# A change to a kernel

A Trainium2 kernel in raw Bass. Each change is traced through the code before it is run; then its result is given, and at the end why.

## The inputs

From the reference program:

~~~python
D_MODEL = 1024
BATCH = 1
SEQ = 256
DEPTH = 2
DEC_BATCH = 8
DEC_SEQ = 1
PAST_LEN = 2048
PAGE_SIZE = 128
HEAD_SIZE = 64
N_HEADS = D_MODEL // HEAD_SIZE
DECAY_LORA = 64
AAA_LORA = 64
GATE_LORA = 128
CONV_WIDTH = 31
D_FF = ((8 * D_MODEL // 3 + 127) // 128) * 128
N_EXPERTS = 8
TOP_K = 2
D_FF_EXPERT = D_FF // 2
N_RWKV = (DEPTH + 1) // 2
N_CONV = DEPTH // 2
RMS_EPS = 1e-6
LN_EPS = 1e-5
GN_EPS = 64e-5
kernel_name = "rwkv7_conformer_conv_hybrid_adaln_step"
~~~

The reference program's inputs, by name, type and shape:

~~~text
x_prompt: float32 [1, 256, 1024]
x_sample: float32 [8, 1, 1024]
state_wkv: float32 [1, 8, 16, 64, 64]
state_shift: float32 [1, 8, 1024]
state_conv: float32 [1, 8, 30, 1024]
c_prompt: float32 [1, 1024]
c_sample: float32 [8, 1024]
ada_w: float32 [2, 1024, 6144]
ada_b: float32 [2, 6144]
norm_mix_g: float32 [2, 1024]
norm_ffn_g: float32 [2, 1024]
rw_mu: float32 [1, 6, 1024]
rw_wr: float32 [1, 1024, 1024]
rw_wk: float32 [1, 1024, 1024]
rw_wv: float32 [1, 1024, 1024]
rw_wo: float32 [1, 1024, 1024]
rw_w0: float32 [1, 1024]
rw_w1: float32 [1, 1024, 64]
rw_w2: float32 [1, 64, 1024]
rw_a0: float32 [1, 1024]
rw_a1: float32 [1, 1024, 64]
rw_a2: float32 [1, 64, 1024]
rw_g1: float32 [1, 1024, 128]
rw_g2: float32 [1, 128, 1024]
rw_kk: float32 [1, 1024]
rw_ka: float32 [1, 1024]
rw_rk: float32 [1, 16, 64]
rw_lnx_g: float32 [1, 1024]
rw_lnx_b: float32 [1, 1024]
cv_pw1_w: float32 [1, 1024, 2048]
cv_pw1_b: float32 [1, 2048]
cv_dw_w: float32 [1, 31, 1024]
cv_dw_b: float32 [1, 1024]
cv_ln_g: float32 [1, 1024]
cv_ln_b: float32 [1, 1024]
cv_pw2_w: float32 [1, 1024, 1024]
cv_pw2_b: float32 [1, 1024]
ffn_w1: float32 [1, 1024, 2816]
ffn_w3: float32 [1, 1024, 2816]
ffn_w2: float32 [1, 2816, 1024]
moe_router_w: float32 [1, 1024, 8]
moe_router_b: float32 [1, 8]
moe_w1: float32 [1, 8, 1024, 1408]
moe_w3: float32 [1, 8, 1024, 1408]
moe_w2: float32 [1, 8, 1408, 1024]
final_g: float32 [1024]
final_ada_w: float32 [1024, 2048]
final_ada_b: float32 [2048]
~~~

## The kernel

This version passes the check below. Parts that the changes do not touch are left out, as marked.

~~~python
from contextlib import ExitStack
import concourse.bass as bass
from concourse import mybir
F32 = mybir.dt.float32
I32 = mybir.dt.int32
ALU = mybir.AluOpType
ACT = mybir.ActivationFunctionType
AX = mybir.AxisListType.X
D = 1024
NB = D // 128
SEQ = 256
NS = 8
T = SEQ + NS
NC = 1 + NS
C = 64
NCH = SEQ // C
# ... lines 17 to 38 left out
    for n, key in enumerate([("ada", n) for n in range(12)] + [("rkv", n) for n in range(12)]
                            + [("ada", n) for n in range(12, 56)] + [("g2", 0)] + [("wo", n) for n in range(4)]):
# ... lines 41 to 44 left out
    for n, key in enumerate(then):
# ... lines 46 to 50 left out
def build(nc, io):
    ctx = ExitStack()
    with ctx:
        arena = ctx.enter_context(nc.sbuf_tensor("arena", [128, 53184], F32))
        top = [0]
        def at(off, *shape):
            n = 1
            for s in shape:
                n *= s
            v = arena[:, off:off + n]
            if len(shape) == 2:
                v = v.rearrange("p (a b) -> p a b", a=shape[0])
            if len(shape) == 3:
                v = v.rearrange("p (a b c) -> p a b c", a=shape[0], b=shape[1])
            return v
# ... lines 66 to 76 left out
        ident = keep(128)
        ones = keep(128)
        bdones = keep(128)
# ... lines 80 to 86 left out
        scr = keep(NB, T)
# ... lines 88 to 93 left out
        csil = keep(NB, 32)
        fold = keep(NC)
        tg = keep(T)
        arow = keep(2, 512)
        id64 = keep(C)
# ... lines 99 to 109 left out
        rt, vt, att, btt, ktt = (at(rw + 2112 * n, NB, T) for n in range(5))
        ck = rw + 5 * 2112
        assert ck + 2112 * 3 >= base + 12 * SLOT
        xx = at(ck, NB, T)
        xi = [at(ck + 2112 * (1 + n), NB, T) for n in range(2)]
        lw = at(ck + 2112 * 3, NB, T)
        cum = at(ck + 2112 * 4, NB, T)
        ex = at(ck + 2112 * 5, NB, T)
        tmp = at(ck + 2112 * 6, NB, T)
        lo1 = at(ck + 2112 * 7, NB, 256)
        lo2 = at(ck + 2112 * 7 + 2048, D)
        st = [at(ck + C * NB * n, NB, C) for n in range(26)]
        p_, pt_, m32, m64, pp_, ppt, p4_, p4t, tt_, ww_, xst, sast = st[:12]
        uu, nt, qbt, qkt, btm, ktm, vtm = (st[12 + 2 * n:14 + 2 * n] for n in range(7))
# ... lines 124 to 131 stand in the diff
        bonus = scr
        oo, scr2 = (at(ck + 2112 * n, NB, T) for n in (4, 5))
        gg = at(ck + C * NB * 26, NB, T)
        hsum = at(ck + C * NB * 26 + 2112, NB, 16)
        hrep = at(ck + C * NB * 26 + 2240, NB, 128)
        gsd = at(ck + C * NB * 26 + 3264, T)
        assert C * NB * 26 + 3264 + T <= 1024 * 18
# ... lines 139 to 178 left out
        mx = at(mt0 + 564, 6)
        silm = at(mt0 + 644, 2, CAP)
        iota_c = at(mt0 + 836, CAP)
# ... lines 182 to 191 stand in the diff
            scat_ev curr curg x_job diff ediff joblist y_out shift_o wkv_o conv_o shb_ready table dve_chain
            pool_chain""".split()
        sems = {name: ctx.enter_context(nc.semaphore(name)) for name in SEMS}
        S = sems.__getitem__
# ... lines 196 to 205 left out
        before = []
        for key, w, s in plan:
            used[s] += 1
            before.append(occupant.get(s))
            occupant[s] = key
            ring = ring1 if len(before) <= n_first else ring2
            piece_of[key] = (ring[s][:, 0:w], s, 16 * used[s])
# ... lines 213 to 239 stand in the diff
        def gbank(c, nm):
            k = GK[c, nm]
            return bank[2 + k % 4], k % 4, k // 4 + 1
        def gfree(c, nm):
            k = GK[c, nm] - 4
            if k < 0:
                return None
            c, nm = GORD[k]
# ... lines 248 to 254 stand in the diff
        def pbank(key):
            k = PK[key]
            return bank[k % 2], k % 2, k // 2 + 1
        def pwait_full(eng, key):
            eng.wait_ge(pfull[pbank(key)[1]], pbank(key)[2])
        def pwait_taken(eng, key):
            eng.wait_ge(pfree[pbank(key)[1]], pbank(key)[2])
        def consumed(eng, key):
            kind, n = key
            if kind == "ada":
                eng.wait_ge(S("ada_mm"), n + 1)
            elif kind == "rkv":
                pwait_full(eng, ("krv"[n // 4], 2 * (n % 4) + 1))
            elif kind in ("wo", "pw2"):
                pwait_full(eng, (kind, 2 * n + 1))
            elif kind == "g2":
                pwait_full(eng, ("g2", NB - 1))
# ... lines 272 to 275 left out
            elif kind == "down":
                pwait_full(eng, ("down", n // 2))
# ... lines 278 to 287 left out
        def _(sp):
            sp.dma_start(cin[:, :, :], io["c"]).then_inc(S("c_in"), 16)
            for n, (key, w, s) in enumerate(plan):
                if before[n]:
                    consumed(sp, before[n])
                if n == n_first:
                    sp.wait_ge(cfull[gbank(NCH - 1, "S")[1]], gbank(NCH - 1, "S")[2])
# ... lines 295 to 297 left out
                if n == 1:
                    sp.dma_start(par, io["par"]).then_inc(S("par_in"), 16)
                if n == 3:
                    sp.dma_start(x[:, :, :], io["x"]).then_inc(S("x_in"), 16)
                if n == 7:
                    sp.dma_start(shf[:, :, :], io["shift"]).then_inc(S("shift_in"), 16)
                    sp.dma_start(lo1[:, :, :], io["lo1"]).then_inc(S("lora_in"), 16)
                    sp.dma_start(lo2, io["lo2"]).then_inc(S("lora_in"), 16)
                if key == ("up", 8):
                    pwait_taken(sp, ("wo", NB - 1))
                    sp.dma_start(cbuf[:, :, 0:CW - 1], io["conv"]).then_inc(S("conv_in"), 16)
                    sp.dma_start(rwt[:, :, :], io["rw"]).then_inc(S("router_in"), 16)
                    sp.dma_start(rbr[0:1, :], io["rb"]).then_inc(S("router_in"), 16)
            last = {s: key for key, w, s in plan}
            sp.wait_ge(S("conv_mm"), NB - NV)
            for f in range(FE):
# ... lines 314 to 316 left out
                if (f + 1) * MSLOT > 12 * SLOT:
                    pwait_full(sp, ("pw2", NB - 1))
                    sp.wait_ge(S("conv_o"), 32)
                sp.dma_start(ring3[f], io["moe"][f]).then_inc(mslot_in[f], 16)
# ... lines 321 to 325 left out
            for j in range(1, NE):
                for f in range(FE):
                    sp.wait_ge(S("job"), (j - 1) * FE + f + 1)
                    sp.dma_start(ring3[f], io["moe"][j * FE + f]).then_inc(mslot_in[f], 16)
# ... lines 330 to 335 left out
            for n in range(NB):
                sp.wait_ge(S("hadd"), 4 * NB + n + 1)
                sp.wait_ge(S("hsamp"), 5)
                sp.dma_start(io["y"][:, n, :], scr[:, n, :]).then_inc(S("y_out"), 16)
# ... lines 340 to 342 left out
            sp.wait_ge(S("s_out"), 16 * NB)
            sp.wait_ge(S("conv_o"), 32)
        @block.tensor
        def _(pe):
# ... lines 347 to 350 left out
            def pstart(key):
                b, i, u = pbank(key)
                if u > 1:
                    pe.wait_ge(pfree[i], u - 1)
                return b
            def pdone(key, ins):
                ins.then_inc(pfull[pbank(key)[1]], 1)
            def folded(m):
                pe.wait_ge(S("ada_row"), m + 1)
                wait(pe, "ada_ev", m)
# ... lines 361 to 366 left out
                ins.then_inc(S("ada_tr"), 1)
            def ada(n):
                if n < 28:
                    wait(pe, "ada_row", n)
                    for p in range(2):
# ... lines 372 to 375 left out
                        ins.then_inc(S("ada_mm"), 1)
# ... lines 377 to 405 left out
            pe.wait_ge(S("csil"), 1)
            ada(0)
            pe.wait_ge(S("consts"), 1)
# ... lines 409 to 415 left out
            pe.wait_ge(S("lora_in"), 32)
            for q, (nm, lo, hi) in enumerate((("lw1", 0, 64), ("la1", 64, 128), ("lg1", 128, 256))):
# ... lines 418 to 422 left out
                pdone((nm, 0), ins)
            for q, nm in enumerate("wa"):
                pwait_taken(pe, (("lw1", 0), ("la1", 0))[q])
                for n in range(NB):
                    b = pstart((nm, n))
                    pdone((nm, n), pe.matmul(b[:, 0:T], lo2[64 * q:64 * q + 64, n * 128:(n + 1) * 128],
                                             ex[64 * q:64 * q + 64, 0, :], start=True, stop=True))
            pe.wait_ge(S("xi"), 4)
# ... lines 431 to 437 stand in the diff
            pe.wait_ge(S("xi"), 6)
            dense("v", lambda m: ("rkv", 8 + m), lambda k: xi[1][:, k, :], range(4))
            pe.wait_ge(S("rk_prod"), 1)
            heads_sum("bon", tmp)
            dense("v", lambda m: ("rkv", 8 + m), lambda k: xi[1][:, k, :], range(4, NB))
            NEED = {
                "P2": ("PT", "P"), "P2T": ("PT", "P"), "U2": ("U1", "P2"), "P4": ("P2", "P2T"), "P4T": ("P2", "P2T"),
                "U3": ("U2", "P4"), "P8": ("P4", "P4T"), "U4": ("U3", "P8"), "T4": ("U4",), "W": ("M32", "T4"),
                "U5": ("U4", "W"), "T5": ("U5",), "W2": ("M64", "T5"), "U6": ("U5", "W2"), "X": ("NT", "S0", "Vtm"),
                "SA": ("U6", "X"), "Y": ("SA", "QBT", "QKT", "Vtm"), "S": ("Btm", "Ktm", "SA", "Vtm")}
# ... lines 448 to 460 left out
            def prod(c, nm):
# ... lines 462 to 465 left out
                if (c, nm) == (0, "Vtm"):
                    pwait_taken(pe, ("v", NB - 1))
                    pwait_taken(pe, ("v", NB - 2))
                if (c, nm) == (0, "M"):
                    pe.wait_ge(S("e_S0"), 1)
                for o_ in NEED.get(nm, ()):
                    pe.wait_ge(S("e_" + o_), c + 1)
                turn = turned(c, nm)
                pairs = [] if turn is not None else tiles(c, nm)
                for hp in range(NB):
                    for q in range(2):
                        p = slice(64 * q, 64 * q + 64)
                        o = b[p, C * hp:C * hp + C]
                        if turn is not None:
                            ins = pe.matmul(o, turn[p, hp, :], ident[p, p], start=True, stop=True)
# ... lines 481 to 486 stand in the diff
                elif step[0] == "g2":
                    w = arrived(("g2", 0))
                    for n in range(NB):
                        b = pstart(("g2", n))
# ... lines 491 to 513 stand in the diff
            ins.then_inc(S("gn_sum"), 1)
            pe.wait_ge(S("gn_rstd"), 1)
            for n in range(NB):
                b = pstart(("gnb", n))
                pdone(("gnb", n), pe.matmul(b[:, 0:T], hrep[0:16, n, :], gsd[0:16, :], start=True, stop=True))
            dense("wo", lambda m: ("wo", m), lambda k: oo[:, k, :], ready=lambda k: pe.wait_ge(S("gn_out"), k + 1))
            channel_sum(scr, squares(2))
            def hidden(nm, keyf, count, taken, full, ready):
                for n in range(count):
                    b, b2 = pstart((nm, n)), bank[4 + n % 2]
                    wait(pe, taken, n - 1)
# ... lines 525 to 546 left out
            def taps(m):
                if m >= 2:
                    pe.wait_ge(S("conv_rot"), 2 * (m - 1))
                pwait_taken(pe, ("pw1", NV + m))
# ... lines 551 to 584 left out
            channel_sum(scr, lambda k: pe.wait_ge(S("ln_square"), k + 1))
            dense("pw2", lambda m: ("pw2", m), lambda k: zz[:, k, :], ready=lambda k: pe.wait_ge(S("z_ready"), k + 1))
            channel_sum(scr, squares(4))
            pe.wait_ge(S("router_in"), 32)
            ready = modulated(4)
            pwait_taken(pe, ("pw2", NB - 1))
            pwait_taken(pe, ("pw2", NB - 2))
# ... lines 592 to 696 left out
        def _(act):
            A = act.activation
            def taken(key, ins):
                ins.then_inc(pfree[pbank(key)[1]], 1)
            def pcopy(key, out, func=ACT.Copy, rows=128, cols=T, **kw):
                pwait_full(act, key)
                b = pbank(key)[0]
                taken(key, A(out, b[0:rows, 0:cols], func, **kw))
            def ada(n):
                if n >= 28:
                    return
                act.wait_ge(S("ada_mm"), 2 * n + 2)
                wait(act, "ada_tr", n - 1)
                A(arow[:, n % 2, :], bank[6][:, :], ACT.Copy).then_inc(S("ada_row"), 1)
# ... lines 711 to 721 left out
            def square(after):
                table(ACT.Sqrt)
                for k in range(NB):
                    if after:
                        pwait_taken(act, (after, k))
                    A(scr[:, k, :], x[:, k, :], ACT.Square).then_inc(S("square"), 1)
# ... lines 728 to 736 left out
            act.wait_ge(S("c_in"), 16)
            act.wait_ge(S("czero"), 1)
            A(csil[:, :, 0:NC], cin[:, :, :], ACT.Silu).then_inc(S("csil"), 1)
            hk = lambda k: h[:, k, 1:T + 1]
            ada(0)
            act.wait_ge(S("consts"), 1)
            ada(1)
            act.wait_ge(S("x_in"), 16)
# ... lines 745 to 752 left out
            act.dma_start(io["shift_out"], shb[:, :, :]).then_inc(S("shift_o"), 16)
            pcopy(("lw1", 0), ex[0:64, 0, :], ACT.Tanh, rows=64)
            pwait_full(act, ("la1", 0))
# ... lines 756 to 776 left out
            for n in range(4):
                pcopy(("v", n), vt[:, n, :])
            for n in range(NB):
                pcopy(("bon", n), scr[:, n, :])
            for n in range(4, NB):
                pcopy(("v", n), vt[:, n, :])
            COPY = {"P2": pp_, "P2T": ppt, "P4": p4_, "P4T": p4t, "P8": pp_, "Btm": btm, "Ktm": ktm, "Vtm": vtm,
                    "T4": tt_, "T5": tt_, "W": ww_, "W2": ww_, "X": xst, "SA": sast}
            for step in STEPS:
                if step[0] == "ada":
                    ada(step[1])
# ... lines 788 to 797 stand in the diff
                        b, i, u = gbank(c, nm)
                        act.wait_ge(cfull[i], u)
                        dst = yy[:, :, C * c:C * c + C] if nm == "Y" else COPY[nm]
                        dst = dst[c % 2] if isinstance(dst, list) else dst
                        A(dst[:, :, :], b.rearrange("p (a b) -> p a b", a=NB), ACT.Copy).then_inc(S("e_" + nm), 1)
            act.wait_ge(S("e_S0"), NCH + 1)
            act.dma_start(io["wkv_out"], s0st[:, :, :]).then_inc(S("wkv_o"), 16)
            table(ACT.Sqrt)
            for n in range(NB):
                pwait_taken(act, ("gnm", n))
                A(scr2[:, n, :], yy[:, n, :], ACT.Square).then_inc(S("gn_square"), 1)
            act.wait_ge(S("gn_sum"), 1)
            A(gsd[0:16, :], bank[6][0:16, 0:T], ACT.Sqrt, bias=eps[0:16, 1:2], scale=1.0 / C).then_inc(S("gn_root"), 1)
# ... lines 811 to 815 left out
            for n in range(NB):
                act.wait_ge(S("glu_mm"), n + 1)
                if n >= 2:
                    pwait_taken(act, ("pw1", n - 2))
                A(gl[:, n % 2, :], bank[4 + n % 2][:, 0:T], ACT.Sigmoid, bias=pc("pw1_b", NB + n))\
                    .then_inc(S("glu_gate"), 1)
            pwait_taken(act, ("pw1", NB - 1))
            act.dma_start(io["convp"], upad[:, :, SEQ:SEQ + CW - 1]).then_inc(S("conv_o"), 16)
            act.dma_start(io["convs"], cbuf[:, :, 1:CW]).then_inc(S("conv_o"), 16)
# ... lines 825 to 842 left out
            for n in range(NB):
                act.wait_ge(S("ln_centered"), n + 1)
                A(scr[:, n, :], zz[:, n, :], ACT.Square).then_inc(S("ln_square"), 1)
# ... lines 846 to 895 left out
        def _(dve):
            chain = [0]
            def link(ins):
                chain[0] += 1
                ins.then_inc(S("dve_chain"), 1)
                dve.wait_ge(S("dve_chain"), chain[0])
            TT, TS, STT = dve.tensor_tensor, dve.tensor_scalar, dve.scalar_tensor_tensor
            def bc(v, n):
                return v.unsqueeze(2).to_broadcast([v.shape[0], v.shape[1], n])
            def mid(v, n):
                return v.unsqueeze(1).to_broadcast([v.shape[0], n, v.shape[1]])
            def ada(n):
                if n:
                    m = n - 1
                    dve.wait_ge(S("ada_tr"), m + 1)
                    o = (m % 2) * 4 * NC
                    TT(mod[:, 4 * m:4 * m + 4, :], bank[7][:, o:o + 4 * NC].rearrange("p (a b) -> p a b", a=4),
                       bc(adab[:, 4 * m:4 * m + 4], NC), ALU.add).then_inc(S("ada_ev"), 1)
            adab = par[:, PCOL["ada_b"]:PCOL["ada_b"] + 112]
            def norm(i, shift, scale, g, dst, wide):
                dve.wait_ge(S("ada_ev"), 4 if i == 1 else 28)
# ... lines 917 to 940 left out
            def taken(key):
                return lambda ins: ins.then_inc(pfree[pbank(key)[1]], 1)
            dve.memset(csil[:, :, :], 0.0).then_inc(S("czero"), 1)
            dve.wait_ge(S("consts"), 1)
# ... lines 945 to 948 left out
            dve.wait_ge(S("par_in"), 16)
            for n in range(4):
                ada(n)
            dve.wait_ge(S("x_in"), 16)
# ... lines 953 to 957 left out
            dve.wait_ge(S("shift_in"), 16)
# ... lines 959 to 962 left out
            def mixture(q, m, after):
                if after:
                    pwait_full(dve, after)
                for k in range(NB):
                    ins = STT(xi[q % 2][:, k, :], xx[:, k, :], pc("mu", m * NB + k), h[:, k, 1:T + 1],
# ... lines 968 to 970 left out
            mixture(1, 4, None)
            ada(5)
# ... lines 973 to 979 stand in the diff
                ins = dve.tensor_tensor_scan(cum[:, n, :], scanm, lw[:, n, :], 0.0, ALU.mult, ALU.add)
            link(ins)
            TT(lw[:, :, :], cum[:, :, :], lw[:, :, :], ALU.subtract).then_inc(S("p1_ready"), 1)
            pwait_taken(dve, ("k", NB - 1))
            pwait_taken(dve, ("k", NB - 2))
            link(TT(btt[:, :, :], ktt[:, :, :], bc(pc("kk", 0, NB), T), ALU.mult))
            TT(scr[:, :, :], btt[:, :, :], btt[:, :, :], ALU.mult).then_inc(S("kk_sq"), 1)
# ... lines 987 to 991 left out
            pwait_taken(dve, ("kks", NB - 1))
            pwait_taken(dve, ("kks", NB - 2))
# ... lines 994 to 997 left out
            pwait_taken(dve, ("r", NB - 1))
            pwait_taken(dve, ("r", NB - 2))
            link(TT(tmp[:, :, :], rt[:, :, :], ktt[:, :, :], ALU.mult))
            TT(tmp[:, :, :], tmp[:, :, :], bc(pc("rk", 0, NB), T), ALU.mult).then_inc(S("rk_prod"), 1)
            dve.wait_ge(S("expc"), 3)
            for k, v in enumerate((rt, ex, ktt, None, btt, att)):
                if v is not None:
                    ins = dve.tensor_copy(smp[:, k * NB:(k + 1) * NB, :], v[:, :, SEQ:T])
# ... lines 1006 to 1010 left out
            for c in range(NCH):
                dve.tensor_copy(ecl[:, :, c:c + 1], ex[:, :, C * c + C - 1:C * c + C])
            dve.memset(s0st[:, :, :], 0.0).then_inc(S("e_S0"), 1)
# ... lines 1014 to 1034 stand in the diff
                    bv = b.rearrange("p (a b) -> p a b", a=NB)
                    if nm in MASK:
                        dve.wait_ge(cfull[i], u)
                        for dst, m, name in MASK[nm]:
                            dst = dst[c % 2] if isinstance(dst, list) else dst
                            TT(dst[:, :, :], bv, mid(m[:, 0:C], NB), ALU.mult).then_inc(S("e_" + name), 1)
                        if nm == "MT":
                            dve.wait_ge(S("e_PT"), c + 1)
                            TT(uu[c % 2][:, :, :], pt_[:, :, :], mid(id64, NB), ALU.add).then_inc(S("e_U1"), 1)
                    elif nm[0] == "U":
# ... lines 1045 to 1047 left out
                    elif nm == "S":
                        dve.wait_ge(cfull[i], u)
                        link(TT(s0st[:, :, :], bv, s0st[:, :, :], ALU.add))
                        TT(s0st[:, :, :], s0st[:, :, :], ecl[:, :, c:c + 1].to_broadcast([128, NB, C]), ALU.mult)\
# ... lines 1052 to 1058 stand in the diff
                taken(("gnm", n))(STT(yy[:, n, :], pbank(("gnm", n))[0][:, 0:T], -1.0 / C, yy[:, n, :],
                                      ALU.mult, ALU.add))
            dve.wait_ge(S("gn_root"), 1)
            dve.reciprocal(gsd[0:16, :], gsd[0:16, :]).then_inc(S("gn_rstd"), 1)
            for n in range(NB + 2):
                if n < NB:
                    pwait_full(dve, ("gnb", n))
                    taken(("gnb", n))(TT(yy[:, n, :], pbank(("gnb", n))[0][:, 0:T], yy[:, n, :], ALU.mult))
                if 1 <= n <= NB:
                    pwait_taken(dve, ("gnb", n - 1))
                    STT(oo[:, n - 1, :], yy[:, n - 1, :], pc("lnx_g", n - 1), bonus[:, n - 1, :], ALU.mult, ALU.add)\
                        .then_inc(S("gn_mid"), 1)
                if n >= 2:
                    if n == 2:
                        pwait_taken(dve, ("g2", NB - 1))
                        pwait_taken(dve, ("g2", NB - 2))
                    dve.wait_ge(S("gn_mid"), n - 1)
                    TT(oo[:, n - 2, :], oo[:, n - 2, :], gg[:, n - 2, :], ALU.mult).then_inc(S("gn_out"), 1)
            for n in range(NB):
                pwait_full(dve, ("wo", n))
# ... lines 1079 to 1081 left out
            pwait_taken(dve, ("wo", NB - 1))
            pwait_taken(dve, ("wo", NB - 2))
            norm(2, 24, 32, pc("norm_ffn_g", 0, NB), lambda k: h[:, k, 1:T + 1], h[:, :, SEQ + 1:T + 1])
            for n in range(NF):
                pwait_taken(dve, ("up", n))
                dve.wait_ge(S("ff_up"), n + 1)
                TT(ff[:, n, :], bank[4 + n % 2][:, 0:T], glf[:, n % 2, :], ALU.mult).then_inc(S("ff_h"), 1)
            for n in range(NB):
                pwait_full(dve, ("down", n))
                residual(pbank(("down", n))[0], n, 40, taken(("down", n)))
            pwait_taken(dve, ("down", NB - 1))
            pwait_taken(dve, ("down", NB - 2))
            norm(3, 48, 56, pc("norm_mix_g", NB, NB), lambda k: h[:, k, 1:T + 1], h[:, :, SEQ + 1:T + 1])
            dve.wait_ge(S("s_out"), 16 * NB)
            dve.wait_ge(S("wkv_o"), 16)
            dve.memset(upad[:, :, 0:CW - 1], 0.0)
            dve.wait_ge(S("conv_in"), 16)
# ... lines 1099 to 1101 left out
            def convolve(upto):
                for k in range(done[0], upto):
                    n, w = taps[k]
                    z = zodd if n == 0 and w % 2 else zz[:, n, 0:SEQ]
                    if w == 0:
                        pwait_taken(dve, ("pw1", n))
# ... lines 1108 to 1118 left out
            for n in range(NB):
                dve.wait_ge(S("glu_gate"), n + 1)
                pwait_full(dve, ("pw1", n))
# ... lines 1122 to 1127 left out
            pwait_taken(dve, ("pw1", NB - 1))
# ... lines 1129 to 1131 left out
            TT(zz[:, :, SEQ:T], smt[:, 0, :, :], bc(pc("dw_b", 0, NB), NS), ALU.add).then_inc(S("conv_done"), 1)
# ... lines 1133 to 1144 left out
            for n in range(NB):
                pwait_full(dve, ("pw2", n))
                residual(pbank(("pw2", n))[0], n, 64, taken(("pw2", n)), bias=pc("pw2_b", n))
            pwait_taken(dve, ("pw2", NB - 1))
            pwait_taken(dve, ("pw2", NB - 2))
# ... lines 1150 to 1174 left out
            def pick(j):
                dve.tensor_copy(cur[:, 0:3].unsqueeze(2), jr[:, :, bass.ds(j, 1)]).then_inc(S("curr"), 1)
                dve.wait_ge(S("curr"), j + 1)
# ... lines 1178 to 1184 stand in the diff
            link(dve.reciprocal(mx[:, 0:3], mx[:, 0:3]))
            link(TT(mx[:, 3:6], mx[:, 0:3], mx[:, 3:6], ALU.mult))
            link(TT(oh1[:, :, :], oh1[:, :, :], bc(mx[:, 0:3], NE), ALU.mult))
            link(TT(oh2[:, :, :], oh2[:, :, :], bc(mx[:, 3:6], NE), ALU.mult))
# ... lines 1189 to 1207 left out
            def job(j):
                for f in range(FE):
                    if f == 1:
                        dve.tensor_copy(cur[:, 3:6].unsqueeze(2), jg[:, :, bass.ds(j, 1)]).then_inc(S("curg"), 1)
# ... lines 1212 to 1242 left out
        def _(pool):
            chain = [0]
            def link(ins):
                chain[0] += 1
                ins.then_inc(S("pool_chain"), 1)
                pool.wait_ge(S("pool_chain"), chain[0])
# ... lines 1249 to 1259 left out
            pool.memset(shb[:, 0, 0:1], 0.0).then_inc(S("consts"), 1)
# ... lines 1261 to 1283 left out
            where(m_su, bdones, -1, 1, -1)
            link(pool.tensor_tensor(m_64t, m_su, m_32t, ALU.subtract))
            link(pool.tensor_tensor(m_32t, m_32t, m_pt, ALU.subtract))
            for m in (m_su, m_p, m_pt, m_32t, m_64t):
                ins = pool.tensor_copy(m[64:128, 0:C], m[64:128, C:2 * C])
# ... lines 1289 to 1314 stand in the diff
                link(AS(out=out, in_=src, compare_op=ALU.is_ge, fill=0.0, base=0, pattern=step, channel_multiplier=cm))
                ins = AS(out=out, in_=out, compare_op=ALU.is_ge, fill=0.0, base=C - 1,
# ... lines 1317 to 1342 stand in the diff
                for a, e in ((q, min(end, q - q % NDG + NDG)), (q - q % NDG + NDG, end)):
                    if a < e:
                        if a >= NDG:
                            pool.wait_ge(S("conv_mm"), (e - 1 - NDG) // CW + 1)
                        n = e - a
                        ins = TTp(diag[:, a % NDG:a % NDG + n, :], id64.unsqueeze(1).to_broadcast([128, n, C]),
                                  pdw[:, NV * CW + a:NV * CW + e].unsqueeze(2).to_broadcast([128, n, C]), ALU.mult)
# ... lines 1350 to 1356 stand in the diff
def _rows(v):
    return v.reshape(-1, 128).T
# ... lines 1359 to 1361 left out
def _layout(np, a):
    f = {k: np.asarray(v) for k, v in a.items()}
    arr = {}
    arr["ada"] = np.concatenate([_cols(f["ada_w"][0]), _cols(f["ada_w"][1]), _cols(f["final_ada_w"])])
# ... lines 1366 to 1394 left out
_OUTS = {"y": (128, NB, T), "shift_out": (128, NB, NC), "wkv_out": (128, NB, C), "state_out": (NB, 128, NS, C),
         "convp": (128, NB, CW - 1), "convs": (128, NB * NS, CW - 1)}
def kernel(**inputs):
# ... lines 1398 to 1402 left out
    io = {k: nc.dram_tensor("in_" + k, a.shape, mybir.dt.from_np(a.dtype), kind="ExternalInput").ap()
          for k, a in arrays.items()}
    io.update({k: nc.dram_tensor("out_" + k, s, F32, kind="ExternalOutput").ap() for k, s in _OUTS.items()})
# ... lines 1406 to 1416 left out
~~~

## The check

Each version is built for the chip and then run in the instruction-level simulator with its race detector on. The run must end, and the outputs must be finite and agree with the reference within bounds. A version can fail by a data race, a semaphore race, a deadlock, NaN or inf, wrong values, a read of memory that it has not written, or a refusal by the build. The simulator fills memory that was never written with NaN and refuses most reads of bytes that still belong to an earlier tile.

## Change 1, to the kernel above

~~~diff
--- before.py
+++ after.py
@@ -124,8 +124,15 @@
         s0st = at(ck + 1024 * 18, NB, C)
         sp0 = ck + 1024 * 19
         smp = at(sp0, 6 * NB, NS)
-        sst = [at(sp0 + 384 + 512 * n, NS, C) for n in range(2)]
-        sq1, sq2, sq3 = (at(sp0 + 384 + 1024 + 512 * n, NS, C) for n in range(3))
+        sst = [at(sp0 + 384 + 512 * n, NS, C) for n in range(4)]
+        rr = at(sp0 + 384 + 2048, 512)
+        sx0 = ck + C * NB * 26 + 3264 + T
+        xa, xr = (at(sx0 + 256 * n, NB, 32) for n in range(2))
+        bk = at(sx0 + 512, 2, 128)
+        vrow = at(sx0 + 768, 2, C)
+        yr = at(sx0 + 896, C)
+        dmask = at(sx0 + 960, NS)
+        assert sx0 + 968 <= ck + 1024 * 18
         ecl = at(sp0 + 384 + 2560, NB, NCH)
         assert sp0 + 384 + 2560 + 32 <= 53184
         yy = h[:, :, 1:T + 1]
@@ -182,10 +189,10 @@
         assert mt0 + 836 + CAP <= 53184, mt0 + 964
         jobi = ctx.enter_context(nc.sbuf_tensor("jobi", [1, 8], I32))
         bank = [ctx.enter_context(nc.psum_tensor(f"bank{n}", [128, 512], F32)) for n in range(8)]
-        SEMS = """czero slots consts masks c_in csil par_in x_in lora_in shift_in conv_in router_in ada_mm ada_row ada_tr ada_ev
+        SEMS = """czero consts c_in csil par_in x_in lora_in shift_in conv_in router_in ada_mm ada_row ada_tr ada_ev
             square norm_sum norm_root hmul hadd hsamp hscaled xx xi kk_sq rk_prod p1_ready expc zeros e_P e_PT
             e_M32 e_M64 e_U1 e_NT e_QBT e_QKT e_U2 e_U3 e_T4 e_U4 e_T5 e_U5 e_U6 e_P2 e_P2T e_P4 e_P4T e_P8
-            e_Btm e_Ktm e_Vtm e_W e_W2 e_X e_SA e_Y e_S0 s_in s_out s_terms s_read s_fold heads_ready
+            e_Btm e_Ktm e_Vtm e_W e_W2 e_X e_SA e_Y e_S0 s_in s_out s_mats s_vrow s_rows s_yrow s_decay bonus_done
             gn_square gn_sum gn_root gn_rstd gn_mid gn_out ff_up ff_h x_new glu_gate glu_mm conv_done tap
             diag conv_mm conv_rot conv_fold conv_ev ln_mean ln_centered ln_square ln_root ln_scaled z_ready logits
             tokmajor tok_ev ranks_in ranked sel selg gath xe_ev w13 sil hev job y_ev sel_t selt_ev scat
@@ -213,27 +220,29 @@
         def pc(name, b, n=1):
             o = PCOL[name] + b
             return par[:, o:o + n]
-        HEAD = """M MT X- sample_b P2 P2T SA- tile QBT sample_a P4 U2 P4T Y- S- NT P8 U3 QKT U4 Btm sample_b
-            T4 tile W Ktm sample_a U5 tile T5 tile W2 Vtm tile U6""".split()
-        STEPS, n_tile, n_sa, n_sb = [], 6, 0, 0
+        HEAD = """M MT X- smp P2 P2T SA- tile QBT P4 U2 P4T Y- S- NT P8 U3 QKT U4 Btm smp
+            T4 tile W Ktm smp U5 tile T5 tile W2 Vtm tile U6""".split()
+        SMP = ["turn 0", "sum 0", "", "update01 0", "update23 0", "read 0", "fold 0", "sum 1", "update01 1", "update23 1",
+               "read 1", "fold 1"]
+        STEPS, n_tile, n_smp = [], 6, 0
         for c in range(NCH):
             for nm in HEAD:
                 if nm == "tile":
                     STEPS.append(("ada", n_tile))
                     n_tile += 1
-                elif nm == "sample_a":
-                    STEPS.append((nm, n_sa))
-                    n_sa += 1
-                elif nm == "sample_b":
-                    if n_sb < n_sa:
-                        STEPS.append((nm, n_sb))
-                        n_sb += 1
+                elif nm == "smp":
+                    if SMP[n_smp]:
+                        STEPS.append(("smp", SMP[n_smp].split()[0], int(SMP[n_smp].split()[1])))
+                    n_smp += 1
                 elif nm[-1] != "-":
                     STEPS.append(("prod", c, nm))
                 elif c:
                     STEPS.append(("prod", c - 1, nm[:-1]))
-        STEPS += [("sample_b", n_sb), ("prod", NCH - 1, "X"), ("ada", n_tile), ("prod", NCH - 1, "SA"), ("ada", n_tile + 1),
+        STEPS += [("prod", NCH - 1, "X"), ("ada", n_tile), ("prod", NCH - 1, "SA"), ("ada", n_tile + 1),
                   ("g2",), ("prod", NCH - 1, "Y"), ("prod", NCH - 1, "S"), ("ada", 28)]
+        SK = {"turn": 0, "sum": 1, "update01": 2, "update23": 4, "read": 6, "fold": 7}
+        def skey(name, bt, n=0):
+            return ("smp", SK[name] + 7 * bt + n)
         GORD = [st_[1:] for st_ in STEPS if st_[0] == "prod"]
         GK = {key: k for k, key in enumerate(GORD)}
         LAST = {"M": "P", "MT": "M64", "S": "S0"}
@@ -248,7 +257,7 @@
             return "e_" + LAST.get(nm, nm), c + 1 + (nm == "S")
         PORD = []
         for nm, k in (("lw1", 1), ("la1", 1), ("lg1", 1), ("w", NB), ("a", NB), ("k", NB), ("r", 4), ("kks", NB), ("r", NB),
-                      ("v", 4), ("bon", NB), ("v", NB), ("smp", 3 * NB), ("g2", NB), ("gnm", NB), ("gnb", NB), ("wo", NB),
+                      ("v", 4), ("bon", NB), ("v", NB), ("smp", 15), ("g2", NB), ("gnm", NB), ("gnb", NB), ("wo", NB),
                       ("up", NF), ("down", NB), ("pw1", NB), ("pw2", NB)):
             PORD += [(nm, n) for n in range(k) if (nm, n) not in PORD]
         PK = {key: k for k, key in enumerate(PORD)}
@@ -431,7 +440,7 @@
             dense("k", lambda m: ("rkv", m), lambda k: xi[1][:, k, :])
             pe.wait_ge(S("xi"), 5)
             dense("r", lambda m: ("rkv", 4 + m), lambda k: xi[0][:, k, :], range(4))
-            pe.wait_ge(S("masks"), 1)
+            pe.wait_ge(S("consts"), 2)
             pe.wait_ge(S("kk_sq"), 1)
             heads_sum("kks", scr)
             dense("r", lambda m: ("rkv", 4 + m), lambda k: xi[0][:, k, :], range(4, NB))
@@ -481,6 +490,38 @@
                         for z, (l, r) in enumerate(pairs):
                             ins = pe.matmul(o, l[p, hp, :], r[p, hp, :], start=(z == 0), stop=(z == len(pairs) - 1))
                 ins.then_inc(cfull[i], 1)
+            def sample(name, bt):
+                if name == "turn":
+                    b = pstart(skey("turn", 0))
+                    pe.wait_ge(S("s_mats"), 1)
+                    for n in range(4):
+                        ins = pe.transpose(b[:, 128 * n:128 * n + 128], rr[:, 128 * n:128 * n + 128], ident)
+                    pdone(skey("turn", 0), ins)
+                elif name in ("sum", "read"):
+                    b = pstart(skey(name, bt))
+                    if name == "sum":
+                        pe.wait_ge(S("s_in"), 64 * (bt + 1))
+                    else:
+                        pwait_taken(pe, skey("update23", bt, 0))
+                        pwait_taken(pe, skey("update23", bt, 1))
+                    for g in range(4):
+                        ins = pe.matmul(b[32 * g:32 * g + 32, :], (xa if name == "sum" else xr)[:, 4 * bt + g, :],
+                                        sst[g].rearrange("p a b -> p (a b)"), start=True, stop=True)
+                    pdone(skey(name, bt), ins)
+                elif name == "fold":
+                    b = pstart(skey("fold", bt))
+                    pe.wait_ge(S("s_yrow"), bt + 1)
+                    rows = ident.rearrange("p (g z b) -> p g z b", g=4, z=4)
+                    for q in range(2):
+                        ins = pe.matmul(b[64 * q:64 * q + 64, 0:32].rearrange("p (g b) -> p g b", g=4), yr,
+                                        rows[:, :, q, :], start=True, stop=True)
+                    pdone(skey("fold", bt), ins)
+                else:
+                    pe.wait_ge(S("s_rows"), bt + 1)
+                    for n in range(2):
+                        b = pstart(skey(name, bt, n))
+                        p = slice(32 * (2 * (name == "update23") + n), 32 * (2 * (name == "update23") + n) + 32)
+                        pdone(skey(name, bt, n), pe.matmul(b[:, :], bk[p, bt, :], rr[p, :], start=True, stop=True))
             for step in STEPS:
                 if step[0] == "prod":
                     prod(step[1], step[2])
@@ -491,23 +532,12 @@
                         pdone(("g2", n), pe.matmul(b[:, 0:T], w[:, n * 128:(n + 1) * 128], tg, start=True, stop=True))
                 elif step[0] == "ada":
                     ada(step[1])
-                elif step[0] == "sample_a":
-                    hp = step[1]
-                    for z in range(2):
-                        b = pstart(("smp", 3 * hp + z))
-                        pe.wait_ge(S("s_terms"), 2 * hp + z + 1)
-                        pdone(("smp", 3 * hp + z), pe.matmul(b[:, :], bdones, (sq1, sq2)[z].rearrange("p a b -> p (a b)"),
-                                                             start=True, stop=True))
                 else:
-                    hp = step[1]
-                    b = pstart(("smp", 3 * hp + 2))
-                    pe.wait_ge(S("s_read"), hp + 1)
-                    pdone(("smp", 3 * hp + 2), pe.matmul(b[:, :], bdones, sq3.rearrange("p a b -> p (a b)"),
-                                                         start=True, stop=True))
+                    sample(step[1], step[2])
             pe.wait_ge(S("e_Y"), NCH)
-            pe.wait_ge(S("s_fold"), NB)
+            pwait_taken(pe, skey("fold", 1))
             heads_sum("gnm", yy)
-            pe.wait_ge(S("heads_ready"), 1)
+            pe.wait_ge(S("consts"), 3)
             for n in range(NB):
                 pe.wait_ge(S("gn_square"), n + 1)
                 ins = pe.matmul(bank[6][0:16, 0:T], hsum[:, n, :], scr2[:, n, :], start=(n == 0), stop=(n == NB - 1))
@@ -788,10 +818,6 @@
                 elif step[0] == "g2":
                     for n in range(NB):
                         pcopy(("g2", n), gg[:, n, :])
-                elif step[0] == "sample_a":
-                    for z in range(2):
-                        key = ("smp", 3 * step[1] + z)
-                        pcopy(key, (sq1, sq2)[z].rearrange("p a b -> p (a b)"), cols=512)
                 elif step[0] == "prod":
                     _, c, nm = step
                     if nm in COPY or nm == "Y":
@@ -973,7 +999,7 @@
             mixture(2, 5, ("lw1", 0))
             mixture(3, 2, ("la1", 0))
             mixture(4, 0, ("lg1", 0))
-            dve.wait_ge(S("masks"), 1)
+            dve.wait_ge(S("consts"), 2)
             pwait_taken(dve, ("w", NB - 1))
             link(TS(lw[:, :, :], lw[:, :, :], DECAY, None, ALU.mult))
             for n in range(NB):
@@ -1014,21 +1040,52 @@
             pwait_taken(dve, ("v", NB - 1))
             pwait_taken(dve, ("v", NB - 2))
             dve.tensor_copy(smp[:, 3 * NB:4 * NB, :], vt[:, :, SEQ:T]).then_inc(S("zeros"), 1)
-            link(TT(bonus[:, :, :], scr[:, :, :], vt[:, :, :], ALU.mult))
-            TT(bonus[:, :, :], bonus[:, :, :], bc(pc("lnx_b", 0, NB), T), ALU.add)
+            dve.tensor_reduce(dmask, ident.rearrange("p (j b) -> p b j", b=NS), AX, ALU.add)
+            def by_sample(v):
+                return v.rearrange("p (a b) -> p a b", a=NS)
+            def sample(name, bt):
+                if name == "turn":
+                    key = skey("turn", 0)
+                    pwait_full(dve, key)
+                    b = pbank(key)[0]
+                    dve.tensor_copy(bk[:, :, :], b[:, 0:256].rearrange("p (i c) -> p i c", i=2))
+                    v = b[:, 256:512].rearrange("p (i c) -> p i c", i=2)
+                    dve.tensor_copy(vrow[:, :, :], v[:, :, 0:C]).then_inc(S("s_vrow"), 1)
+                    dve.wait_ge(S("s_vrow"), 1)
+                    taken(key)(TT(vrow[:, :, :], v[:, :, C:2 * C], vrow[:, :, :], ALU.add))
+                    pwait_taken(dve, key)
+                elif name == "sum":
+                    key = skey("sum", bt)
+                    pwait_full(dve, key)
+                    if bt:
+                        dve.wait_ge(S("s_yrow"), bt)
+                    taken(key)(TT(by_sample(rr), by_sample(pbank(key)[0]), mid(vrow[:, bt, :], NS), ALU.add))
+                    pwait_taken(dve, key)
+                    TT(by_sample(rr), by_sample(rr), bc(dmask, C), ALU.mult).then_inc(S("s_rows"), 1)
+                elif name == "read":
+                    key = skey("read", bt)
+                    pwait_full(dve, key)
+                    taken(key)(TT(by_sample(rr), by_sample(pbank(key)[0]), bc(dmask, C), ALU.mult))
+                    pwait_taken(dve, key)
+                    dve.tensor_reduce(yr, rr.rearrange("p (a b) -> p b a", a=NS), AX, ALU.add).then_inc(S("s_yrow"), 1)
+                elif name == "fold":
+                    key = skey("fold", bt)
+                    pwait_full(dve, key)
+                    taken(key)(dve.tensor_copy(yy[:, 4 * bt:4 * bt + 4, SEQ:T],
+                                               pbank(key)[0][:, 0:32].rearrange("p (g b) -> p g b", g=4)))
+                else:
+                    for n in range(2):
+                        key, g = skey(name, bt, n), 2 * (name == "update23") + n
+                        pwait_full(dve, key)
+                        dve.wait_ge(S("s_decay"), 4 * bt + g + 1)
+                        taken(key)(TT(sst[g][:, :, :], by_sample(pbank(key)[0]), sst[g][:, :, :], ALU.add))
             MASK = {"M": [(p_, m_p, "P")], "MT": [(pt_, m_pt, "PT"), (m32, m_32t, "M32"), (m64, m_64t, "M64")],
                     "NT": [(nt, m_su, "NT")], "QBT": [(qbt, m_iu, "QBT")], "QKT": [(qkt, m_iu, "QKT")]}
             for step in STEPS:
                 if step[0] == "ada":
                     ada(step[1])
-                elif step[0] == "sample_b":
-                    hp = step[1]
-                    key = ("smp", 3 * hp + 2)
-                    pwait_full(dve, key)
-                    v = TT(sq3[:, :, :], pbank(key)[0].rearrange("p (a b) -> p a b", a=NS), mid(id64, NS), ALU.mult)
-                    taken(key)(v)
-                    pwait_taken(dve, key)
-                    dve.tensor_reduce(yy[:, hp, SEQ:T], sq3[:, :, :], AX, ALU.add).then_inc(S("s_fold"), 1)
+                elif step[0] == "smp":
+                    sample(step[1], step[2])
                 elif step[0] == "prod":
                     _, c, nm = step
                     b, i, u = gbank(c, nm)
@@ -1052,7 +1109,8 @@
                             .then_inc(S("e_S0"), 1)
                         dve.wait_ge(S("e_S0"), c + 2)
             dve.wait_ge(S("e_Y"), NCH)
-            dve.wait_ge(S("s_fold"), NB)
+            pwait_taken(dve, skey("fold", 1))
+            dve.wait_ge(S("bonus_done"), 1)
             dve.wait_ge(S("ada_ev"), 28)
             for n in range(NB):
                 pwait_full(dve, ("gnm", n))
@@ -1178,7 +1236,7 @@
                 for t in range(3):
                     ins = TS(sel[:, t, :], iota_c, cur[:, t:t + 1], None, ALU.is_equal)
                 ins.then_inc(S("sel"), 1)
-            dve.wait_ge(S("slots"), 1)
+            dve.wait_ge(S("consts"), 4)
             pick(0)
             dve.wait_ge(S("ediff"), 1)
             link(TS(mx[:, 0:3], mx[:, 3:6], 1.0, None, ALU.add))
@@ -1289,26 +1347,33 @@
             link(ins)
             pool.iota(iota_e, pattern=[[-1, NE]], base=NE, channel_multiplier=0, allow_small_or_imprecise_dtypes=True)
             pool.iota(eidx, pattern=[[0, 2], [1, NE]], base=0, channel_multiplier=0,
-                      allow_small_or_imprecise_dtypes=True).then_inc(S("masks"), 1)
-            pool.wait_ge(S("masks"), 1)
+                      allow_small_or_imprecise_dtypes=True).then_inc(S("consts"), 1)
+            pool.wait_ge(S("consts"), 2)
             pool.wait_ge(S("zeros"), 1)
             TTp = pool.tensor_tensor
-            def vec(k, hp):
-                return smp[:, k * NB + hp, :].unsqueeze(2).to_broadcast([128, NS, C])
             def load(hp):
-                if hp >= 2:
-                    pool.wait_ge(S("s_out"), 16 * (hp - 1))
-                pool.dma_start(sst[hp % 2][:, :, :], io["state"][hp]).then_inc(S("s_in"), 16)
-            def terms(hp):
-                s = sst[hp % 2]
-                pool.wait_ge(S("s_in"), 16 * (hp + 1))
-                if hp:
-                    pwait_full(pool, ("smp", 3 * hp - 1))
-                TTp(sq1[:, :, :], s[:, :, :], vec(4, hp), ALU.mult).then_inc(S("s_terms"), 1)
-                TTp(sq2[:, :, :], id64.unsqueeze(1).to_broadcast([128, NS, C]), vec(3, hp), ALU.mult)\
-                    .then_inc(S("s_terms"), 1)
-            load(0)
-            terms(0)
+                if hp >= 4:
+                    pool.wait_ge(S("s_out"), 16 * (hp - 3))
+                pool.dma_start(sst[hp % 4][:, :, :], io["state"][hp]).then_inc(S("s_in"), 16)
+            for hp in range(4):
+                load(hp)
+            own_head = bdones.rearrange("p (z c) -> p z c", z=2)[:, :, 0]
+            def of_own_head(out, k):
+                v = smp[:, k * NB:(k + 1) * NB, :].unsqueeze(2).to_broadcast([128, NB, 2, NS])
+                m = own_head.unsqueeze(1).unsqueeze(3).to_broadcast([128, NB, 2, NS])
+                return TTp(out.rearrange("p n (z b) -> p n z b", z=2), v, m, ALU.mult)
+            pool.memset(xa[:, :, 16:32], 0.0)
+            pool.memset(xr[:, :, 16:32], 0.0)
+            xk, xv = (rr[:, 256 * n:256 * n + 256].rearrange("p (n c) -> p n c", n=NB) for n in range(2))
+            pool.memset(xv[:, :, 0:16], 0.0)
+            of_own_head(xk[:, :, 0:16], 5)
+            of_own_head(xk[:, :, 16:32], 2)
+            of_own_head(xv[:, :, 16:32], 3)
+            of_own_head(xa[:, :, 0:16], 4)
+            of_own_head(xr[:, :, 0:16], 0).then_inc(S("s_mats"), 1)
+            link(TTp(bonus[:, :, :], scr[:, :, :], vt[:, :, :], ALU.mult))
+            TTp(bonus[:, :, :], bonus[:, :, :], pc("lnx_b", 0, NB).unsqueeze(2).to_broadcast([128, NB, T]), ALU.add)\
+                .then_inc(S("bonus_done"), 1)
             link(pool.memset(hrep[0:16, :, :], 1.0))
             for out, src, cm, step in ((hsum, ones.rearrange("p (a b) -> p a b", a=NB), 1, [[128, NB], [-C, 16]]),
                                        (hrep[0:16, :, :], hrep[0:16, :, :], -C, [[128, NB], [1, 128]])):
@@ -1317,26 +1382,19 @@
                          pattern=[[-a, b] for a, b in step], channel_multiplier=-cm)
                 if cm > 0:
                     link(ins)
-            ins.then_inc(S("heads_ready"), 1)
-            for step in STEPS:
-                if step[0] == "sample_a":
-                    hp = step[1]
-                    s = sst[hp % 2]
-                    if hp + 1 < NB:
-                        load(hp + 1)
-                    pwait_taken(pool, ("smp", 3 * hp))
-                    pwait_taken(pool, ("smp", 3 * hp + 1))
-                    TTp(sq1[:, :, :], sq1[:, :, :], vec(5, hp), ALU.mult)
-                    TTp(sq2[:, :, :], sq2[:, :, :], vec(2, hp), ALU.mult)
-                    link(TTp(s[:, :, :], s[:, :, :], vec(1, hp), ALU.mult))
-                    link(TTp(s[:, :, :], s[:, :, :], sq1[:, :, :], ALU.add))
-                    link(TTp(s[:, :, :], s[:, :, :], sq2[:, :, :], ALU.add))
-                    if hp:
-                        pool.wait_ge(S("s_fold"), hp)
-                    TTp(sq3[:, :, :], s[:, :, :], vec(0, hp), ALU.mult).then_inc(S("s_read"), 1)
-                    pool.dma_start(io["state_out"][hp], s[:, :, :]).then_inc(S("s_out"), 16)
-                    if hp + 1 < NB:
-                        terms(hp + 1)
+            ins.then_inc(S("consts"), 1)
+            for bt in range(2):
+                pwait_full(pool, skey("sum", bt))
+                for g in range(4):
+                    decay = smp[:, NB + 4 * bt + g, :].unsqueeze(2).to_broadcast([128, NS, C])
+                    TTp(sst[g][:, :, :], sst[g][:, :, :], decay, ALU.mult).then_inc(S("s_decay"), 1)
+                for g in range(4):
+                    pwait_taken(pool, skey(("update01", "update23")[g // 2], bt, g % 2))
+                    pool.dma_start(io["state_out"][4 * bt + g], sst[g][:, :, :]).then_inc(S("s_out"), 16)
+                if bt == 0:
+                    pwait_full(pool, skey("read", bt))
+                    for hp in range(4, NB):
+                        load(hp)
             pwait_full(pool, ("down", NB - 1))
             pdw = par[:, PCOL["dw"]:PCOL["dw"] + NB * CW]
             for q, end in zip(DIAGS, DIAGS[1:] + [CW * (NB - NV)]):
@@ -1350,7 +1408,7 @@
                 ins.then_inc(S("diag"), 1)
             pwait_full(pool, ("pw2", 0))
             pool.iota(iota_c, pattern=[[1, CAP]], base=0, channel_multiplier=0, allow_small_or_imprecise_dtypes=True)\
-                .then_inc(S("slots"), 1)
+                .then_inc(S("consts"), 1)
 def _blocks(w):
     k, n = w.shape
     return w.reshape(k // 128, 128, n // 128, 128).transpose(2, 1, 0, 3)
~~~

### Trace

1. Hunks in order.
 - Layout: `sst` becomes four tiles, `rr` (512 words) is added, and `xa`, `xr`, `bk`, `vrow`, `yr`, `dmask` sit at `sx0`. `sq1`–`sq3` go.
 - Semaphores: `slots`, `masks`, `heads_ready` fold into `consts`. `s_terms`, `s_read`, `s_fold` go, and `s_mats`, `s_vrow`, `s_rows`, `s_yrow`, `s_decay`, `bonus_done` arrive.
 - STEPS: twelve `smp` places. PORD: `("smp", 15)` replaces 24.
 - PE: `sample()` with turn, sum, update, read, fold.
 - ACT: the `sample_a` copies go.
 - DVE: `sample()` and `dmask` are added; the bonus leaves.
 - Pool: four loads at once, operand matrices, bonus, decay, state stores, second loads.

2. Space. `C*NB*26` = 13312, so `sx0` = ck+13312+3264+264 = ck+16840. The end is +968 = ck+17808, under ck+18432. From sp0: smp takes 384, sst 2048 and rr 512, up to 384+2560, where `ecl` starts. Nothing overlaps `ecl`.

3. Do the new tiles hit `lo2` (ck+16832 to ck+17856)? They do. PE last reads `lo2` in the w/a matmuls. Pool writes after `zeros`, which DVE raises after both final `v` banks are taken, and PE issued those products later. MATMULs complete in program order, so this is ordered. `dmask` is written by DVE after the same waits.

4. PSUM count. `skey` gives turn 0, sum 1, update01 2–3, update23 4–5, read 6, fold 7; for bt=1 it gives 8, 9–10, 11–12, 13, 14. That is 15 keys, in the order of SMP. The head has three `smp` places over four chunks, 12 in all, and SMP has 12 entries (one empty). `g2` follows all of them on PE. Every key has one `pdone` and one DVE `taken`, so `pstart` counts hold.

5. Arithmetic of turn. `xk` rows after the transpose are 32g+8z+b from slot 5 and 32g+16+8z+b from slot 2, masked by `own_head[p,z]=bdones[p,64z]`. `xv` has zeros in columns 0:16 and slot 3 in 16:32. `vrow` adds the two 64-column halves; one half is zero, so each row holds its own head's v. That add has one PSUM input. `wait_ge(S("s_vrow"), 1)` orders its SBUF input.

6. Arithmetic of sum and update. Each sum matmul is [128,32] by [128,512] into partitions 32g, four separate quadrants of a bank, so each `start=True` clears its own. `dmask[p,b]` is 1 where p%8==b, so only b'=b survives. The update uses 32 rows of `bk` and `rr`, giving b⊗sa + k⊗v per head. The two row tiles go to alternating banks and the next pair waits for `pfree`; the Trainium skill's PSUM page forbids different row tiles in one bank at once, and these are kept apart.

7. Arithmetic of read and fold. `yr[32g+8z+b, v]` is reduced over samples. `rows[:, :, q, :]` picks 32g+8q+b, and the output lands at partition 64q+v, column (g,b), matching `yy[:, 4*bt+g, SEQ+b]`. The decay comes before the add, as in the old code.

8. `rr` reuse. The turn's transposes finish before DVE passes `pwait_full`. Update reads finish before `read` writes `rr`, because DVE has waited for both update23 banks. `sum 1` waits `s_yrow`≥1 before overwriting. `yr` for bt=1 is written after `fold 0` is full. These close.

9. Could the moved bonus read `vt` while SP loads ring2? SP waits for the last `S`. Before that, PE waits for update23 taken, which DVE gives after `s_decay`, which Pool raises after the linked instructions that follow the bonus. DVE waits `bonus_done` before reading. Ordered.

10. `consts` values: 1 from the `shb` memset, 2 from `eidx`, 3 from `hsum`/`hrep`, 4 from `iota_c`, all on Pool in sequence. The printed waits are renamed to match. Left-out lines cannot be checked for another increment.

11. Progress. Pool waits sum 0, decays, waits updates 0–3, then read 0, then loads; PE's `sum 1` needs `s_in`≥128. No engine waits backwards in STEPS, so no cycle appears.

12. `s_in`. The waits are 64 and 128. Four loads are issued, all four are needed, and the second four go only after read 0, when 64 has been reached. A full count is safe with shared increments.

13. `s_out` at the reload. Can the partial count be met by the wrong store? For bt=0 Pool issues `pool.dma_start(io["state_out"][4 * bt + g], ...).then_inc(S("s_out"), 16)` four times, with only `pwait_taken` between them, and nothing waits for `s_out`. Then `load(4)` runs `pool.wait_ge(S("s_out"), 16 * (hp - 3))`, that is 16, with up to four stores in flight.

14. Following it: sixteen counts may come as four from each of four stores, or from store 1 whole. `load(4)` may then be issued while store 0 is still in flight. `load(5)` at 32 and `load(6)` at 48 have the same weakness; only `load(7)` at 64 is a full count. The Trainium skill's DMA page says two in-flight DMAs sharing a semaphore can satisfy such a wait early, and that completion is not FIFO per issuing engine.

15. Does another wait cover it? `pwait_full(pool, skey("read", 0))` shows only that PE finished reading. The removed code issued one store, then waited 16 for it before the next store, so one was outstanding. Of the other printed shared DMA semaphores, `lora_in`, `router_in` and `conv_o` are awaited at full totals. No line closes this one.

16. Remaining places: the three-free-dimension operands of `of_own_head` give each operand at most three element steps besides the partition, and Pool touches no PSUM. The bt=1 stores are awaited later at `16 * NB`, a full count.

17. Weighing. The sample arithmetic, banks and order hold. The one open fault is the partial wait on `s_out`, present on every run as a wait that different stores' increments can meet. The forecast is a semaphore race at the loads of the second half. The remaining doubt is whether the detector credits stores on one queue with order.

Verdict before the run: it fails with a semaphore race (chance of passing: 27 in 100).

### Result

The version failed with a semaphore race.

~~~text
SemaphoreRace: Pool (I-14471) waits for semaphore $158 s_out >= 16, which can be met by Pool (I-14462) (incremented it to 16) and also by Pool (I-14468) (incremented it to 64): on hardware the wait may pass after either.
~~~

## Trying a fix

Steps 13 and 14 found this fault: I-14471 is the wait for 16 in `load(4)`, and I-14462 and I-14468, which brought `s_out` to 16 and 64, belong to the four unordered stores. Every reload must wait for their full count, 64.

~~~diff
--- before.py
+++ after.py
@@ -1354,5 +1354,5 @@
             def load(hp):
                 if hp >= 4:
-                    pool.wait_ge(S("s_out"), 16 * (hp - 3))
+                    pool.wait_ge(S("s_out"), 64)
                 pool.dma_start(sst[hp % 4][:, :, :], io["state"][hp]).then_inc(S("s_in"), 16)
             for hp in range(4):
~~~

At 64 all four first-half stores have landed, so no subset can pass the wait and no `sst` tile is reloaded while being read. The second-half stores are issued after these waits, so their counts cannot interfere, and the waits for `16 * NB` stay full totals. Four stores give exactly 64, so no deadlock follows. The remaining risk is a fault hidden behind this one, in left-out lines or the sample arithmetic; it looks small. Chance of passing: 85 in 100.

The patched version passed the check.

The run confirms that the wait for 64 cures the race and that no further fault hid behind it in the check; the patched version was not run on a chip. It gives up an overlap: `load(4)` to `load(6)` now also wait for stores of tiles after their own. One semaphore per `sst` tile would avoid that, so the full count is not the only cure. The printed waits for `16 * NB` are full totals and need no mending.

## Why change 1 failed

The deciding rule behind the message: when a wait counts increments of DMAs, an increment that it does not count must be ordered after the wait or after the increments that the wait counts. The wait for 16 counts store 0, and stores 1 to 3 are ordered after neither. The Trainium skill's DMA page gives the reason: DMAs in flight together on one semaphore can fill a partial count before the first has landed. Before the change, each wait in `load` equalled the total of the stores issued so far, so it was a full count.

A chip is exposed to the early pass too: by that page it happens on trn2. `load(4)` could then overwrite `sst[0]` while store 0 still reads it, if the two packets concerned run on different DMA engines, since nothing is ordered across engines. Within one queue of one engine the later packet's write comes after the earlier packet's read, which might hide the fault. No run here showed corrupted data.

The trace in hindsight. Steps 13 and 14 decided it.

Step 15 is false in "then waited 16 for it before the next store, so one was outstanding". In the removed loop the wait sat in `load(hp + 1)`, which is skipped at `hp` 7, so stores 6 and 7 could be outstanding together. For `hp` 1 to 6 the wait of 16 to 96 did cover every earlier store; the final `16 * NB` is a full count.

Step 10 rested on left-out lines for further `consts` increments; the patched version passed with those waits as they stand. The first result settles step 17's doubt: sharing one queue did not make the detector order the stores' increments.

To carry over. When a change lets several DMAs that share one semaphore be in flight together, recheck each wait carried over from the one-at-a-time version: a count below the total of those issued can be met by a mix of them, unless the increments left out of the count are ordered after those in it.
